# A change to a kernel

A Trainium2 kernel in Tile for eight cores. Each change is traced through the code before it is run; then its result is given, and at the end why.

## The inputs

From the reference program:

~~~python
D_MODEL = 1024
BATCH = 1
SEQ = 512
DEPTH = 1
CONV_CH = 512
CONV_K = 3
N_HEADS = 8
HEAD_DIM = 64
N_KV = 2
HPG = N_HEADS // N_KV
ATTN_W = N_HEADS * HEAD_DIM
KV_W = N_KV * HEAD_DIM
MIX_W = CONV_CH + ATTN_W
CMP_BLOCK = 32
CMP_STRIDE = 16
CMP_HIDDEN = 256
SEL_BLOCK = 64
SEL_TOP = 16
WINDOW = 512
Q_BLOCK = 64
N_GATES = 3 * N_HEADS
PEER_HEADS = 8
PEER_NKEYS = 128
PEER_EXPERTS = PEER_NKEYS * PEER_NKEYS
PEER_DKEY = 256
PEER_TOPK = 16
PEER_CHUNK = 128
EPS = 1e-6
NEG_INF = -1e30
FORCE = 1e4
COL_SIZES = [CONV_CH, CONV_CH, CONV_CH, ATTN_W, KV_W, KV_W, KV_W, KV_W, KV_W, KV_W, N_GATES]
IN_COLS = sum(COL_SIZES)
SPLIT_POINTS = list(np.cumsum(COL_SIZES)[:-1])
kernel_name = "hybrid_conv_nsa_peer_layer"
_drawn_inputs = setup_float32
def setup_float32(seed: int = 0) -> dict:
    key = jax.random.key(0)
    ks = jax.random.split(key, 20)
    f32 = jnp.float32
    nrm = lambda k, shape, sc: jax.random.normal(k, shape, f32) * sc
    L = DEPTH
    return {
        "x": nrm(ks[0], (BATCH, SEQ, D_MODEL), 1.0),
        "ln1": 1.0 + nrm(ks[1], (L, D_MODEL), 0.02),
        "w_in": nrm(ks[2], (L, D_MODEL, IN_COLS), D_MODEL ** -0.5),
        "conv_w": nrm(ks[3], (L, CONV_K, CONV_CH), CONV_K ** -0.5),
        "cmp_pos_k": nrm(ks[4], (L, CMP_BLOCK, HEAD_DIM), 0.1),
        "cmp_pos_v": nrm(ks[5], (L, CMP_BLOCK, HEAD_DIM), 0.1),
        "cmp_k_w1": nrm(ks[6], (L, CMP_BLOCK * HEAD_DIM, CMP_HIDDEN), (CMP_BLOCK * HEAD_DIM) ** -0.5),
        "cmp_k_w2": nrm(ks[7], (L, CMP_HIDDEN, HEAD_DIM), CMP_HIDDEN ** -0.5),
        "cmp_v_w1": nrm(ks[8], (L, CMP_BLOCK * HEAD_DIM, CMP_HIDDEN), (CMP_BLOCK * HEAD_DIM) ** -0.5),
        "cmp_v_w2": nrm(ks[9], (L, CMP_HIDDEN, HEAD_DIM), CMP_HIDDEN ** -0.5),
        "gn_conv": 1.0 + nrm(ks[10], (L, CONV_CH), 0.02),
        "gn_attn": 1.0 + nrm(ks[11], (L, ATTN_W), 0.02),
        "w_out": nrm(ks[12], (L, MIX_W, D_MODEL), MIX_W ** -0.5),
        "ln2": 1.0 + nrm(ks[13], (L, D_MODEL), 0.02),
        "peer_wq": nrm(ks[14], (L, D_MODEL, PEER_HEADS * PEER_DKEY), D_MODEL ** -0.5),
        "peer_subkeys": nrm(ks[15], (L, PEER_HEADS, 2, PEER_NKEYS, PEER_DKEY // 2), (PEER_DKEY // 2) ** -0.5),
        "peer_u": nrm(ks[16], (L, PEER_EXPERTS, D_MODEL), D_MODEL ** -0.5),
        "peer_v": nrm(ks[17], (L, PEER_EXPERTS, D_MODEL), 0.5),
        "ln_f": 1.0 + nrm(ks[18], (D_MODEL,), 0.02),
    }
def setup_float32(seed=0):
    import zlib
    import numpy as np
    out = dict(_drawn_inputs(seed))
    spreads = {}
    factors = {'cmp_pos_k': 2.694, 'ln_f': 2.903}
    for name, (base, spread) in spreads.items():
        noise = np.random.default_rng([zlib.crc32(name.encode()), seed]).standard_normal(out[name].shape)
        drawn = base * np.exp(spread * noise) if base else spread * noise
        out[name] = __import__('jax').numpy.asarray(drawn.astype(out[name].dtype))
    for name, factor in factors.items():
        out[name] = (out[name] * factor).astype(out[name].dtype)
    return out
def setup_inputs():
    return {k: jnp.asarray(v).astype(jnp.bfloat16) for k, v in setup_float32(0).items()}
~~~

## The kernel

This version passes the check below. Parts that the changes do not touch are left out, as marked.

~~~python
import concourse.tile as tile
import concourse.bass as bass
from concourse import mybir
BF = mybir.dt.bfloat16
F32 = mybir.dt.float32
I32 = mybir.dt.int32
U32 = mybir.dt.uint32
AF = mybir.ActivationFunctionType
ALU = mybir.AluOpType
AX = mybir.AxisListType
RG = [list(range(8))]
NEG = -1e30
EPS = 1e-6
GRP = [("kc", 0), ("vc", 64), ("q", 128), ("ch", 192), ("ks", 256), ("cb", 320),
       ("kw", 384), ("cc", 448), ("vs", 512), ("vw", 576)]
def input_shard_spec():
    s8 = ("core_a", "core_b", "hbm")
    return {
        "conv_w": (None, None, s8),
        "peer_wq": (None, None, s8),
        "peer_subkeys": (None, s8, None, None, None),
        "peer_u": (None, s8, None),
        "peer_v": (None, s8, None),
    }
def bc(ap, dim, n):
    a = ap.unsqueeze(dim)
    shp = list(a.shape)
    shp[dim] = n
    return a.to_broadcast(shp)
def kernel(tc, ins, outs):
    nc = tc.nc
    V, S, G, T, SY = nc.vector, nc.scalar, nc.gpsimd, nc.tensor, nc.sync
# ... lines 33 to 43 stand in the diff
    ms_cm = tc.manual_schedule(engines={ET.PE, ET.Activation, ET.DVE, ET.Pool, ET.SP})
    ms_cm.__enter__()
    sb_cm = tc.sbuf_pool(name="sb", bufs=1)
    sb = sb_cm.__enter__()
    ps_cm = tc.psum_pool(name="ps", bufs=1)
    ps = ps_cm.__enter__()
    def pa(shape, dt, name):
        return ps.tile(shape, dt, name=name, tag="pa", bufs=2)
    def pu(shape, dt, name):
        return ps.tile(shape, dt, name=name, tag="pu", bufs=2)
    def pc(shape, dt, name):
        return ps.tile(shape, dt, name=name, tag="pc", bufs=2)
    bigB = sb.tile([128, 8192], BF, name="bigB", tag="B")
    x = bigB[:, 0:4096].rearrange("p (i d) -> p i d", i=4)
    xT = bigB[:, 4096:8192].rearrange("p (k t) -> p k t", k=8)
    ln1r = sb.tile([1, 1024], BF, name="ln1r")
    for i in range(4):
# ... lines 61 to 67 stand in the diff
    src = {"q": 1536 + pid * 64, "ch": pid * 64, "cb": 512 + pid * 64, "cc": 1024 + pid * 64,
           "kc": 2048 + grp * 64, "vc": 2176 + grp * 64, "ks": 2304 + grp * 64,
           "vs": 2432 + grp * 64, "kw": 2560 + grp * 64, "vw": 2688 + grp * 64}
    posn = sb.tile([32, 2, 64], BF, name="posn")
    for n_, (nm, o) in enumerate(GRP):
        SY.dma_start(out=w[:, :, o:o + 64], in_=wi[:, :, bass.ds(src[nm], 64)])
        if n_ == 1:
            for b, pn in enumerate(["cmp_pos_k", "cmp_pos_v"]):
                SY.dma_start(out=posn[:, b, :], in_=ins[pn][0])
    SY.dma_start(out=w[:, :, 640:643], in_=wi[:, :, bass.ds(2816 + pid * 3, 3)])
    w2 = sb.tile([128, 2, 2, 64], BF, name="w2")
    for b, (wn, w2n) in enumerate([("cmp_k_w1", "cmp_k_w2"), ("cmp_v_w1", "cmp_v_w2")]):
        for hf in range(2):
            SY.dma_start(out=w1[b * 64:(b + 1) * 64, hf * 16:hf * 16 + 16],
                         in_=ins[wn][0, hf * 1024:hf * 1024 + 1024].rearrange("(l d) h -> d l h", d=64))
        SY.dma_start(out=w2[:, b], in_=ins[w2n][0].rearrange("(m p) d -> p m d", p=128))
    cw = sb.tile([128, 3], BF, name="cw")
    SY.dma_start(out=cw[64:128, :], in_=ins["conv_w"][0].rearrange("k c -> c k"))
    gnT = sb.tile([128, 8], BF, name="gnT")
    SY.dma_start(out=gnT[0:64, :], in_=ins["gn_attn"][0].rearrange("(r p) -> p r", p=64))
    SY.dma_start(out=gnT[64:128, :], in_=ins["gn_conv"][0].rearrange("(r p) -> p r", p=64))
    ln2T = sb.tile([128, 8], BF, name="ln2T")
    SY.dma_start(out=ln2T[:], in_=ins["ln2"][0].rearrange("(k p) -> p k", p=128))
    xo = sb.tile([64, 1024], BF, name="xo")
    SY.dma_start(out=xo[:], in_=ins["x"][0, bass.ds(pid * 64, 64), :])
    wo = sb.tile([128, 8, 1024], BF, name="wo", tag="C")
    for r in range(0, 8, 4):
        SY.dma_start(out=wo[64:128, r:r + 4, :], in_=ins["w_out"][0, r * 64:r * 64 + 256, :].rearrange("(r p) c -> p r c", p=64))
        SY.dma_start(out=wo[0:64, r:r + 4, :], in_=ins["w_out"][0, 512 + r * 64:512 + r * 64 + 256, :].rearrange("(r p) c -> p r c", p=64))
    wrm = sb.tile([128, 512], BF, name="wrm", tag="mixT")
    V.memset(wrm[:], 0.0)
    onesb = sb.tile([128, 128], BF, name="onesb")
    V.memset(onesb[:], 1.0)
# ... lines 101 to 106 stand in the diff
    vcA = sb.tile([31, 65], BF, name="vcA")
    V.memset(vcA[:], 1.0)
    nmb = sb.tile([128, 2, 4, 65], BF, name="nmb")
    V.memset(nmb[:], 0.0)
    blk1 = sb.tile([128, 128], BF, name="blk1")
    V.memset(blk1[:], 0.0)
    V.memset(blk1[0:64, 0:64], 1.0)
    V.memset(blk1[64:128, 64:128], 1.0)
    zer = sb.tile([128, 128], F32, name="zer")
    V.memset(zer[:], 0.0)
    qTs = [sb.tile([65, 512], BF, name=f"qT{b}") for b in range(2)]
# ... lines 118 to 123 stand in the diff
            T.matmul(pw[:], lhsT=wrm[:, 0:128], rhs=wrm[:], start=True, stop=True)
    spin(4)
    lnp = [pa([128, 512], F32, f"lnp{hf}") for hf in range(2)]
    for hf in range(2):
# ... lines 128 to 135 stand in the diff
    xn = [sb.tile([128, 1024], BF, name=f"xn{i}", tag="us", bufs=4) for i in range(4)]
    def square(i):
        if i != 2:
            S.activation(xn[i][:], x[:, i, :], AF.Square, accum_out=ss[:, i:i + 1])
        else:
            V.scalar_tensor_tensor(out=xn[i][:], in0=x[:, i, :], scalar=1.0, in1=x[:, i, :], op0=ALU.mult, op1=ALU.mult, accum_out=ss[:, i:i + 1])
    def rstd(i):
# ... lines 143 to 174 stand in the diff
    V.tensor_copy(posT[:], ppos[:])
    cmsk = sb.tile([128, 128], BF, name="cmsk")
    G.affine_select(out=cmsk[:], in_=zer[:], pattern=[[-1, 128]], compare_op=ALU.is_ge, fill=NEG, base=0, channel_multiplier=1)
    cmskT = sb.tile([128, 128], BF, name="cmskT")
    G.affine_select(out=cmskT[:], in_=zer[:], pattern=[[1, 128]], compare_op=ALU.is_ge, fill=NEG, base=0, channel_multiplier=-1)
    bmsk = sb.tile([128, 4, 31], BF, name="bmsk")
    G.affine_select(out=bmsk[:], in_=zer[:, 0:124].rearrange("p (i n) -> p i n", i=4), pattern=[[128, 4], [-16, 31]], compare_op=ALU.is_ge, fill=NEG, base=-31, channel_multiplier=1)
    hasc = sb.tile([128, 4], F32, name="hasc")
    G.affine_select(out=hasc[:], in_=onesf[:, 0:4], pattern=[[128, 4]], compare_op=ALU.is_ge, fill=0.0, base=-31, channel_multiplier=1)
    def proj(base):
        p = pa([128, 512], F32, "pp")
        for k in range(8):
            T.matmul(p[:], lhsT=w[:, k, base:base + 128], rhs=xT[:, k, :], start=k == 0, stop=k == 7)
        return p
    H = slice(64, 128)
    p = proj(0)
    bk = sb.tile([128, 32, 31], BF, name="bk", tag="bk")
    win = p[:].rearrange("p (n l) -> p l n", l=16)
    for jh in range(2):
        V.tensor_tensor(out=bk[:, jh * 16:jh * 16 + 16, :], in0=win[:, :, jh:jh + 31], in1=bc(posT[:, jh * 16:jh * 16 + 16], 2, 31), op=ALU.add)
    ch = sb.tile([128, 512], F32, name="ch", tag="ch")
    cb = sb.tile([128, 512], F32, name="cb", tag="cb")
    z = sb.tile([128, 514], F32, name="z", tag="z")
    yv = sb.tile([128, 512], F32, name="yv", tag="yv")
    cwf = sb.tile([128, 3], F32, name="cwf")
    mixT = sb.tile([128, 512], BF, name="mixT", tag="mixT")
    G.memset(z[H, 0:2], 0.0)
    G.tensor_copy(cwf[H, :], cw[H, :])
    p = proj(128)
    V.tensor_scalar(out=qTs[0][0:64, :], in0=p[0:64, :], scalar1=0.125, scalar2=None, op0=ALU.mult)
    S.copy(ch[H, :], p[H, :])
    G.tensor_copy(qTs[1][0:64, :], qTs[0][0:64, :])
# ... lines 207 to 219 stand in the diff
            T.transpose(pn[:, i * 128:(i + 1) * 128], nmb[:, b, i, :], idb[:])
        V.tensor_copy(qTs[b][64:65, :], pn[64:65, :])
    PT = {}
    def sexp(b):
        PTb = sb.tile([128, 4, 512], BF, name="PT", tag="Gs", bufs=2)
        for j in range(4):
            n = 512 - j * 128
            st = (pa if j % 2 else pu)([128, 512], F32, "st")
            T.matmul(st[:, 0:n], lhsT=kTs[b][:, j * 128:(j + 1) * 128], rhs=qTs[b][:, j * 128:512], start=True, stop=False)
# ... lines 229 to 252 stand in the diff
    def hidden(b):
        ph = pc([128, 2, 31], F32, f"ph{b}")
        R_ = slice(b * 64, b * 64 + 64)
        for m in range(2):
            for l in range(32):
                T.matmul(ph[:, m, :], lhsT=w1[R_, l, m * 128:(m + 1) * 128], rhs=bk[R_, l, :], start=l == 0, stop=l == 31)
        phf = ph[:].rearrange("p m n -> p (m n)")
        S.activation(hy[:, b], phf, AF.Square, scale=0.21145928)
        V.tensor_copy(hx[:, b], phf)
        V.scalar_tensor_tensor(out=hy[:, b], in0=hy[:, b], scalar=1.0, in1=hx[:, b], op0=ALU.add, op1=ALU.mult)
# ... lines 263 to 277 stand in the diff
        T.matmul(psc[:, i, :], lhsT=qTs[0][0:64, i * 128:(i + 1) * 128], rhs=kcT[:], start=False, stop=i == 3)
    nmc = sb.tile([128, 4], F32, name="nmc")
    V.tensor_reduce(out=nmc[:], in_=psc[:], axis=AX.X, op=ALU.max, negate=True)
    ec = sb.tile([128, 4, 31], F32, name="ec")
# ... lines 282 to 305 stand in the diff
    pcT = sb.tile([31, 4, 128], BF, name="pcT")
    V.tensor_copy(pcT[:], ptc[:])
# ... lines 308 to 343 stand in the diff
    mg = sb.tile([128, 8, 64], F32, name="mg", tag="lnb")
    V.tensor_tensor(out=mg[:], in0=mixR[:], in1=bc(gn32[:], 2, 64), op=ALU.mult)
    pss = pc([128, 64], F32, "pss")
    for r in range(8):
        T.matmul(pss[:], lhsT=blk1[:], rhs=sq[:, r, :], start=r == 0, stop=r == 7)
    rmx = sb.tile([128, 64], F32, name="rmx")
    V.tensor_scalar(out=rmx[:], in0=pss[:], scalar1=1.0 / 512, scalar2=EPS, op0=ALU.mult, op1=ALU.add)
    S.activation(rmx[:], rmx[:], AF.Ln)
# ... lines 352 to 357 stand in the diff
        T.matmul(hT[:, d, :], lhsT=xo[:, ds_], rhs=idb[0:64, 0:64], start=True, stop=False)
        for r in range(8):
            T.matmul(hT[:, d, :], lhsT=wo[:, r, ds_], rhs=mn[:, r, :], start=False, stop=r == 7)
    sq2 = sb.tile([128, 8, 64], BF, name="sq2", tag="sq")
    S.activation(sq2[:], hT[:], AF.Square)
    hl = sb.tile([128, 8, 64], F32, name="hl", tag="cb")
    V.tensor_tensor(out=hl[:], in0=hT[:], in1=bc(l2f[:], 2, 64), op=ALU.mult)
    ps2 = pc([128, 64], F32, "ps2")
    for d in range(8):
        T.matmul(ps2[:], lhsT=onesb[:], rhs=sq2[:, d, :], start=d == 0, stop=d == 7)
    r2 = sb.tile([128, 64], F32, name="r2")
    V.tensor_scalar(out=r2[:], in0=ps2[:], scalar1=1.0 / 1024, scalar2=EPS, op0=ALU.mult, op1=ALU.add)
    S.activation(r2[:], r2[:], AF.Ln)
# ... lines 371 to 401 stand in the diff
    G.iota(ior[:], pattern=[[1, 16]], base=0, channel_multiplier=0, allow_small_or_imprecise_dtypes=True)
    thr = sb.tile([128, 16], F32, name="thr")
    G.iota(thr[:, 0:5], pattern=[[16, 5]], base=0, channel_multiplier=0, allow_small_or_imprecise_dtypes=True)
    G.iota(thr[:, 5:16], pattern=[[2, 11]], base=80, channel_multiplier=0, allow_small_or_imprecise_dtypes=True)
    selm = sb.tile([128, 4, 64], BF, name="selm")
    G.memset(selm[:], 0.0)
    for c in range(4):
        V.tensor_reduce(out=selm[:, c, c * 16:c * 16 + 16], in_=idb[:].rearrange("p (r t) -> p t r", r=8), axis=AX.X, op=ALU.add)
    Hg = sb.tile([128, 16, 512], BF, name="Hg", tag="B")
    hps = {}
    def experts(e, ks=range(8)):
        if 0 in ks:
            hps[e] = pa([128, 512], F32, "ph")
        for k in ks:
            T.matmul(hps[e][:], lhsT=uT[:, e, k, :], rhs=xav[:, k], start=k == 0, stop=k == 7)
        if 7 in ks:
            S.activation(Hg[:, e, :], hps[e][:], AF.Gelu_apprx_tanh)
    qq = sb.tile([128, 2, 512], BF, name="qq", tag="ch")
    for c in range(2):
        pq = pa([128, 512], F32, "pq")
        for k in range(8):
            T.matmul(pq[:], lhsT=wq[:, k, c * 128:(c + 1) * 128], rhs=xav[:, k], start=k == 0, stop=k == 7)
        (S.copy if c == 0 else V.tensor_copy)(qq[:, c, :], pq[:])
    sc = []
    for i2 in range(2):
        psx = pc([128, 2, 2, 128], F32, "psx")
        for i in range(2):
            for c in range(2):
                ii = i2 * 2 + i
                T.matmul(psx[:, i, c, :], lhsT=qq[:, c, ii * 128:(ii + 1) * 128], rhs=skT[:, c, :], start=True, stop=True)
        sct = sb.tile([128, 2, 2, 128], F32, name="sc", tag="sc", bufs=2)
        S.copy(sct[:], psx[:])
# ... lines 434 to 440 stand in the diff
        tmp = [sb.tile([128, 128], F32, name="tmp", tag="tmp", bufs=2) for _ in range(2)]
        val = [sc[i // 2][:, i % 2, c, :] for c in range(2)]
        for c in range(2):
            V.max(out=sv[:, i, c, 0:8], in_=val[c])
        for c in range(2):
            V.match_replace(out=tmp[c][:], in_to_replace=sv[:, i, c, 0:8], in_values=val[c], imm_value=-3e38)
        for c in range(2):
            V.max(out=sv[:, i, c, 8:16], in_=tmp[c][:])
        for c in range(2):
            V.max_index(out=si[:, i, c, 0:8], in_max=sv[:, i, c, 0:8], in_values=val[c])
        for c in range(2):
            V.max_index(out=si[:, i, c, 8:16], in_max=sv[:, i, c, 8:16], in_values=tmp[c][:])
    cand = sb.tile([128, 4, 102], F32, name="cand", tag="bk")
    V.tensor_tensor(out=cand[:, :, 0:80].rearrange("p i (a b) -> p i a b", a=5), in0=bc(sv[:, :, 0, 0:5], 3, 16), in1=bc(sv[:, :, 1, :], 2, 5), op=ALU.add)
    V.tensor_tensor(out=cand[:, :, 80:102].rearrange("p i (a b) -> p i a b", a=11), in0=bc(sv[:, :, 0, 5:16], 3, 2), in1=bc(sv[:, :, 1, 0:2], 2, 11), op=ALU.add)
    best = sb.tile([128, 4, 16], F32, name="best")
    pos = sb.tile([128, 4, 16], U32, name="pos")
    for i0 in range(0, 4, 2):
        tm2 = [sb.tile([128, 102], F32, name="tm2", tag="tm2", bufs=2) for _ in range(2)]
        for d in range(2):
            V.max(out=best[:, i0 + d, 0:8], in_=cand[:, i0 + d, :])
        for d in range(2):
            V.match_replace(out=tm2[d][:], in_to_replace=best[:, i0 + d, 0:8], in_values=cand[:, i0 + d, :], imm_value=-3e38)
        for d in range(2):
            V.max(out=best[:, i0 + d, 8:16], in_=tm2[d][:])
        for d in range(2):
            V.max_index(out=pos[:, i0 + d, 0:8], in_max=best[:, i0 + d, 0:8], in_values=cand[:, i0 + d, :])
        for d in range(2):
            V.max_index(out=pos[:, i0 + d, 8:16], in_max=best[:, i0 + d, 8:16], in_values=tm2[d][:])
# ... lines 470 to 472 left out
    V.tensor_tensor(out=eg[:], in0=best[:], in1=best[:, :, 0:1].to_broadcast([128, 4, 16]), op=ALU.subtract)
    S.activation(eg[:], eg[:], AF.Exp)
    sif = sb.tile([128, 4, 2, 16], F32, name="sif")
    V.tensor_copy(sif[:], si[:])
    ds1 = sb.tile([128, 4, 16], F32, name="ds1")
    V.tensor_copy(ds1[:, :, 0:1], sif[:, :, 0, 0:1])
    V.tensor_tensor(out=ds1[:, :, 1:16], in0=sif[:, :, 0, 1:16], in1=sif[:, :, 0, 0:15], op=ALU.subtract)
    pf = sb.tile([128, 4, 16], F32, name="pf")
    V.tensor_copy(pf[:], pos[:])
    m14 = sb.tile([128, 4, 16], U32, name="m14")
    mf = sb.tile([128, 4, 16], F32, name="mf")
    V.tensor_scalar(out=mf[:], in0=pf[:], scalar1=80.0, scalar2=14.0, op0=ALU.is_lt, op1=ALU.mult)
    V.tensor_scalar(out=m14[:], in0=mf[:], scalar1=1.0, scalar2=None, op0=ALU.add)
    V.tensor_tensor(out=m14[:], in0=pos[:], in1=m14[:], op=ALU.bitwise_and)
    r2f = sb.tile([128, 4, 16], F32, name="r2f")
    V.tensor_copy(r2f[:], m14[:])
    def lookup(v, pp, cmpv, op, tab):
        oh = sb.tile([128, 4, 16, 16], F32, name="oh", tag="xl")
        ohv = oh[:].rearrange("p i k r -> p (i k) r")
        V.tensor_tensor(out=ohv, in0=bc(pp[:].rearrange("p i k -> p (i k)"), 2, 16), in1=bc(cmpv[:], 1, 64), op=op)
        V.tensor_tensor(out=oh[:], in0=oh[:], in1=bc(tab, 2, 16), op=ALU.mult)
        V.tensor_reduce(out=rt[:, :, v, :], in_=oh[:], axis=AX.X, op=ALU.add)
    rs3 = sb.tile([16, 3, 512], BF, name="rs3", tag="z")
    def send(v):
        prt = pc([16, 512], BF, "prt")
        for i in range(4):
            T.transpose(prt[:, i * 128:(i + 1) * 128], rt[:, i, v, :], idb[:])
        V.tensor_copy(rs3[:, v, :], prt[:])
    lookup(0, pf, thr, ALU.is_ge, ds1[:])
    V.tensor_reduce(out=zg[:], in_=eg[:], axis=AX.X, op=ALU.add)
    V.reciprocal(zg[:], zg[:])
# ... lines 504 to 525 stand in the diff
        Ah = sb.tile([128, 128, 16], BF, name="Ah", tag="us", bufs=4)
        ts_ = slice(c * 16, c * 16 + 16)
        V.tensor_tensor(out=Bh[:], in0=iotT[:], in1=bc(rr[:, 1, ts_], 1, 128), op=ALU.is_equal)
        V.tensor_tensor(out=Ah[:], in0=iotT[:], in1=bc(rr[:, 0, ts_], 1, 128), op=ALU.is_equal)
        V.tensor_tensor(out=Ah[:], in0=Ah[:], in1=bc(rr[:, 2, ts_], 1, 128), op=ALU.mult)
        oneh[c] = (Bh, Ah)
    Gss = {}
    def gates(c, part):
        Bh, Ah = oneh[c]
        if part == 0:
            Gss[c] = sb.tile([128, 8, 16, 16], BF, name="Gs", tag="Gs", bufs=2)
        Gs = Gss[c]
        for t4 in (part * 2, part * 2 + 1):
            pg = pc([128, 4, 128], F32, "pg")
            for t in range(4):
                T.matmul(pg[:, t, :], lhsT=Bh[:, :, t4 * 4 + t], rhs=Ah[:, :, t4 * 4 + t], start=True, stop=True)
            S.copy(Gs[:, :, :, t4 * 4:t4 * 4 + 4].rearrange("p s i t -> p t (s i)"), pg[:])
        if part == 1:
            collective(Gr[:, c], Gs[:].rearrange("p s i t -> p s (i t)"), rearrange="R p S f -> S p R f")
    Acs = {}
    def gated(c):
        ts_ = slice(c * 16, c * 16 + 16)
        Acs[c] = sb.tile([128, 16, 8, 16], BF, name="Ac", tag="Ac", bufs=2)
        V.tensor_tensor(out=Acs[c][:], in0=Gr[:, c].rearrange("p r (i t) -> p i r t", i=16),
                        in1=Hg[:].rearrange("p i (r t) -> p i r t", r=8)[:, :, :, ts_], op=ALU.mult)
    Ys = {}
    def values(c, hf, es=range(16)):
        if 0 in es:
            if hf == 0:
                Ys[c] = sb.tile([128, 1024], BF, name="Y", tag="sc", bufs=2)
            Ys[c, hf] = pu([128, 512], F32, "pyt")
        pyt = Ys[c, hf]
        for e in es:
            T.matmul(pyt[:], lhsT=Acs[c][:, e].rearrange("p r t -> p (r t)"), rhs=vt[:, e, hf * 512:(hf + 1) * 512], start=e == 0, stop=e == 15)
        if 15 in es:
            (V.tensor_copy if hf == 0 else S.copy)(Ys[c][:, hf * 512:(hf + 1) * 512], pyt[:])
    def add(c, hf):
        T.matmul(hp[hf][:], lhsT=selm[:, c, :], rhs=Yr[:, c, hf * 512:(hf + 1) * 512], start=False, stop=c == 3, skip_group_check=True)
    SEND = "R (S t) f -> S (R t) f"
    onehots(0)
    experts(9)
    experts(10)
# ... lines 568 to 578 stand in the diff
    Yr = sb.tile([128, 4, 1024], BF, name="Yr", tag="xa")
    yr = sb.tile([64, 8, 1024], BF, name="yr", tag="U")
    gated(0)
    onehots(2)
    gated(1)
# ... lines 584 to 599 stand in the diff
    add(1, 0)
# ... lines 601 to 606 stand in the diff
    ss3 = sb.tile([64, 2], F32, name="ss3")
    hlf = sb.tile([64, 1024], F32, name="hlf", tag="xl")
    jk3 = sb.tile([64, 1024], BF, name="jk3", tag="yv")
    yo = sb.tile([64, 1024], BF, name="yo")
    def norm():
        for hf in range(2):
            S.activation(jk3[:, hf * 512:(hf + 1) * 512], hp[hf][:], AF.Square, accum_out=ss3[:, hf:hf + 1])
        for hf in range(2):
            V.tensor_tensor(out=hlf[:, hf * 512:(hf + 1) * 512], in0=hp[hf][:], in1=lnfb[:, hf * 512:(hf + 1) * 512], op=ALU.mult)
        V.tensor_tensor(out=ss3[:, 0:1], in0=ss3[:, 0:1], in1=ss3[:, 1:2], op=ALU.add)
        V.tensor_scalar(out=ss3[:, 0:1], in0=ss3[:, 0:1], scalar1=1.0 / 1024, scalar2=EPS, op0=ALU.mult, op1=ALU.add)
        S.activation(ss3[:, 0:1], ss3[:, 0:1], AF.Ln)
        S.activation(ss3[:, 0:1], ss3[:, 0:1], AF.Exp, scale=-0.5)
        V.tensor_scalar(out=yo[:, 0:512], in0=hlf[:, 0:512], scalar1=ss3[:, 0:1], scalar2=None, op0=ALU.mult)
        S.activation(yo[:, 512:1024], hlf[:, 512:1024], AF.Copy, scale=ss3[:, 0:1])
# ... lines 622 to 637 stand in the diff
    SY.dma_start(out=outv[48:64], in_=yr[48:64])
    ps_cm.__exit__(None, None, None)
    sb_cm.__exit__(None, None, None)
    ms_cm.__exit__(None, None, None)
    lp.__exit__(None, None, None)
~~~

## The check

Each version is built for the chip and then run in the instruction-level simulator with its race detector on. The run must end, and the outputs must be finite and agree with the reference within bounds. A version can fail by a data race, a semaphore race, a deadlock, NaN or inf, wrong values, a read of memory that it has not written, or a refusal by the build. The simulator fills memory that was never written with NaN and refuses most reads of bytes that still belong to an earlier tile. Tile gives a tile its slot at its first write; tiles of one tag take their slots in the order in which the code first writes them, while other ready work may be reordered; a deadlock over slots is found when the kernel is built.

## Change 1, to the kernel above

~~~diff
--- before.py
+++ after.py
@@ -33,11 +33,19 @@
     pid = nc.partition_id()
     grp = pid // 4
     S.preload_act_table_set("natural_log_exp_and_others")
+    block = []
+    def enter(*outs, n=1):
+        cm = tc.collective(replica_groups=RG, shared_outs=list(outs), sems=n)
+        block[:] = [cm, cm.__enter__()]
+        return block[1]
+    def leave():
+        block[0].__exit__(None, None, None)
     def collective(out, in_, **pat):
-        with tc.collective(replica_groups=RG, shared_outs=[out], sems=1) as cc:
-            (sem,) = cc.sems
-            inc = cc.remote_dma_broadcast_einops(out, in_, remote_sem=sem, **pat)
-            cc.wait_inc(sem, inc, acquire=[out])
+        cc = block[1]
+        (sem,) = cc.sems
+        inc = cc.remote_dma_broadcast_einops(out, in_, remote_sem=sem, **pat)
+        cc.wait_inc(sem, inc, acquire=[out])
+        leave()
     lp = nc.allow_low_precision(reason="sums of small integers, exact in bf16")
     lp.__enter__()
     ET = mybir.EngineType
@@ -61,7 +69,7 @@
         SY.dma_start(out=x[:, i, :], in_=ins["x"][0, i * 128:(i + 1) * 128, :])
         if i == 0:
             SY.dma_start(out=ln1r[:], in_=ins["ln1"][:, :])
-    bigA = sb.tile([128, 8 * 644 + 32 * 256], BF, name="bigA", tag="A")
+    bigA = sb.tile([128, 16384], BF, name="bigA")
     w = bigA[:, 0:8 * 644].rearrange("p (k c) -> p k c", k=8)
     w1 = bigA[:, 8 * 644:8 * 644 + 32 * 256].rearrange("p (l h) -> p l h", l=32)
     wi = ins["w_in"][0].rearrange("(k p) c -> p k c", p=128)
@@ -101,6 +109,8 @@
     idb = sb.tile([128, 128], BF, name="idb")
     onesf = sb.tile([128, 128], F32, name="onesf")
     V.memset(onesf[:], 1.0)
+    idf = sb.tile([128, 128], F32, name="idf")
+    G.affine_select(out=idf[:], in_=onesf[:], pattern=[[-1, 128]], compare_op=ALU.is_equal, fill=0.0, base=0, channel_multiplier=1)
     G.affine_select(out=idb[:], in_=onesf[:], pattern=[[-1, 128]], compare_op=ALU.is_equal, fill=0.0, base=0, channel_multiplier=1)
     vvA = sb.tile([128, 4, 2, 65], BF, name="vvA")
     V.memset(vvA[:], 1.0)
@@ -118,6 +128,8 @@
     kTs = [sb.tile([65, 512], BF, name=f"kT{b}") for b in range(2)]
     for b in range(2):
         V.memset(kTs[b][64:65, :], 1.0)
+    mixR = sb.tile([128, 8, 64], BF, name="mixR")
+    enter(mixR[:])
     pw = pc([128, 512], F32, "pw")
     def spin(n):
         for _ in range(n):
@@ -128,8 +140,8 @@
         T.matmul(lnp[hf][:], lhsT=onesb[0:1, :], rhs=ln1r[:, hf * 512:(hf + 1) * 512], start=True, stop=True)
     lnb = sb.tile([128, 1024], BF, name="lnb", tag="lnb")
     for hf in range(2):
-        S.copy(lnb[:, hf * 512:(hf + 1) * 512], lnp[hf][:])
-    spin(8)
+        V.tensor_copy(lnb[:, hf * 512:(hf + 1) * 512], lnp[hf][:])
+    spin(9)
     ss = sb.tile([128, 4], F32, name="ss")
     rs = sb.tile([128, 4], F32, name="rs")
     xl = sb.tile([128, 1024], F32, name="xl", tag="xl")
@@ -143,32 +155,42 @@
         V.tensor_scalar(out=rs[:, i:i + 1], in0=ss[:, i:i + 1], scalar1=1.0 / 1024, scalar2=EPS, op0=ALU.mult, op1=ALU.add)
         S.activation(rs[:, i:i + 1], rs[:, i:i + 1], AF.Ln)
         S.activation(rs[:, i:i + 1], rs[:, i:i + 1], AF.Exp, scale=-0.5)
+    def scaled(i):
+        V.scalar_tensor_tensor(out=xn[i][:], in0=x[:, i, :], scalar=rs[:, i:i + 1], in1=lnb[:], op0=ALU.mult, op1=ALU.mult)
     def turn_x(i):
         pt = pu([128, 8, 128], BF, "ptx")
         for k in range(8):
             T.transpose(pt[:, k, :], xn[i][:, k * 128:(k + 1) * 128], idb[:])
-        V.tensor_copy(xT[:, 0:5, i * 128:(i + 1) * 128], pt[:, 0:5, :])
-        S.copy(xT[:, 5:8, i * 128:(i + 1) * 128], pt[:, 5:8, :])
+        return pt
+    def keep_x(i, pt, split):
+        t_ = slice(i * 128, (i + 1) * 128)
+        if split:
+            V.tensor_copy(xT[:, 0:split, t_], pt[:, 0:split, :])
+        S.copy(xT[:, split:8, t_], pt[:, split:8, :])
     G.tensor_tensor(out=xl[:], in0=x[:, 1, :], in1=lnb[:], op=ALU.mult)
     square(0)
     square(1)
     rstd(0)
     square(2)
-    V.scalar_tensor_tensor(out=xn[0][:], in0=x[:, 0, :], scalar=rs[:, 0:1], in1=lnb[:], op0=ALU.mult, op1=ALU.mult)
     square(3)
+    scaled(0)
     rstd(1)
     rstd(2)
+    S.activation(xn[1][:], xl[:], AF.Copy, scale=rs[:, 1:2])
     rstd(3)
-    S.activation(xn[1][:], xl[:], AF.Copy, scale=rs[:, 1:2])
-    turn_x(0)
-    spin(2)
-    V.scalar_tensor_tensor(out=xn[2][:], in0=x[:, 2, :], scalar=rs[:, 2:3], in1=lnb[:], op0=ALU.mult, op1=ALU.mult)
-    turn_x(1)
-    V.scalar_tensor_tensor(out=xn[3][:], in0=x[:, 3, :], scalar=rs[:, 3:4], in1=lnb[:], op0=ALU.mult, op1=ALU.mult)
-    spin(2)
-    turn_x(2)
-    spin(2)
-    turn_x(3)
+    scaled(2)
+    p0 = turn_x(0)
+    spin(1)
+    keep_x(0, p0, 0)
+    p1 = turn_x(1)
+    spin(1)
+    scaled(3)
+    keep_x(1, p1, 4)
+    p2 = turn_x(2)
+    spin(1)
+    keep_x(2, p2, 5)
+    p3 = turn_x(3)
+    keep_x(3, p3, 5)
     posT = sb.tile([128, 32], F32, name="posT")
     ppos = pc([128, 32], BF, "ppos")
     T.transpose(ppos[:], posn[:].rearrange("l b d -> l (b d)"), idb[0:32, 0:32])
@@ -207,13 +229,12 @@
     p = proj(256)
     V.tensor_copy(kTs[0][0:64, :], p[0:64, :])
     S.copy(cb[H, :], p[H, :])
-    def smax(b):
-        for i in range(4):
-            n = (i + 1) * 128
-            s_ = ps.tile([128, 512], F32, name="s_", tag=f"h{i % 2}", bufs=1)
-            T.matmul(s_[:, 0:n], lhsT=qTs[0][0:64, i * 128:n], rhs=kTs[b][0:64, 0:n], start=True, stop=False)
-            T.matmul(s_[:, i * 128:n], lhsT=idb[:], rhs=cmsk[:], start=False, stop=True)
-            V.tensor_reduce(out=nmb[:, b, i, 64:65], in_=s_[:, 0:n], axis=AX.X, op=ALU.max, negate=True)
+    def smax(b, i):
+        n = (i + 1) * 128
+        s_ = ps.tile([128, 512], F32, name="s_", tag=f"h{i % 2}", bufs=1)
+        T.matmul(s_[:, 0:n], lhsT=qTs[0][0:64, i * 128:n], rhs=kTs[b][0:64, 0:n], start=True, stop=False)
+        T.matmul(s_[:, i * 128:n], lhsT=idb[:], rhs=cmsk[:], start=False, stop=True)
+        V.tensor_reduce(out=nmb[:, b, i, 64:65], in_=s_[:, 0:n], axis=AX.X, op=ALU.max, negate=True)
     def smaxT(b):
         pn = pc([65, 512], BF, "pn")
         for i in range(4):
@@ -229,24 +250,6 @@
             T.matmul(st[:, 0:128], lhsT=idb[:], rhs=cmskT[:], start=False, stop=True)
             PT[b, j] = PTb[:, j]
             S.activation(PT[b, j][:, 0:n], st[:, 0:n], AF.Exp)
-    p = proj(384)
-    smax(0)
-    V.tensor_copy(kTs[1][0:64, :], p[0:64, :])
-    V.tensor_tensor(out=z[H, 2:514], in0=p[H, :], in1=ch[H, :], op=ALU.mult)
-    gts = sb.tile([128, 4, 3], F32, name="gts")
-    for i2 in range(2):
-        pv = pa([128, 2, 131], F32, "pv")
-        for i in range(2):
-            for k in range(8):
-                T.matmul(pv[:, i, :], lhsT=xT[:, k, (i2 * 2 + i) * 128:(i2 * 2 + i + 1) * 128], rhs=w[:, k, 512:643], start=k == 0, stop=k == 7)
-        S.copy(vvA[:, i2 * 2:i2 * 2 + 2, :, 0:64], pv[:, :, 0:128].rearrange("p i (b d) -> p i b d", b=2))
-        S.activation(gts[:, i2 * 2:i2 * 2 + 2, :], pv[:, :, 128:131], AF.Exp, scale=-1.0)
-    S.activation(yv[H, :], z[H, 2:514], AF.Copy, scale=cwf[H, 2:3])
-    smaxT(0)
-    smax(1)
-    sexp(0)
-    S.activation(gts[:], gts[:], AF.Ln, bias=onesf[:, 0:1])
-    S.activation(gts[:], gts[:], AF.Exp, scale=-1.0)
     hx = sb.tile([128, 2, 62], F32, name="hx")
     hy = sb.tile([128, 2, 62], F32, name="hy")
     hid = sb.tile([128, 2, 2, 31], BF, name="hid")
@@ -263,15 +266,39 @@
         S.activation(hy[:, b], hy[:, b], AF.Exp, scale=-1.5957691216057308)
         S.activation(hy[:, b], hy[:, b], AF.Ln, bias=onesf[:, 0:1])
         S.activation(hy[:, b], hy[:, b], AF.Exp, scale=-1.0)
+    def hidden_out(b):
         V.tensor_tensor(out=hid[:, b].rearrange("p m n -> p (m n)"), in0=hx[:, b], in1=hy[:, b], op=ALU.mult)
-    smaxT(1)
+    gts = sb.tile([128, 4, 3], F32, name="gts")
+    def vproj(i2):
+        pv = pa([128, 2, 131], F32, "pv")
+        for i in range(2):
+            for k in range(8):
+                T.matmul(pv[:, i, :], lhsT=xT[:, k, (i2 * 2 + i) * 128:(i2 * 2 + i + 1) * 128], rhs=w[:, k, 512:643], start=k == 0, stop=k == 7)
+        S.copy(vvA[:, i2 * 2:i2 * 2 + 2, :, 0:64], pv[:, :, 0:128].rearrange("p i (b d) -> p i b d", b=2))
+        S.activation(gts[:, i2 * 2:i2 * 2 + 2, :], pv[:, :, 128:131], AF.Exp, scale=-1.0)
+    smax(0, 0)
+    smax(0, 1)
+    p = proj(384)
+    V.tensor_copy(kTs[1][0:64, :], p[0:64, :])
+    smax(0, 2)
+    smax(0, 3)
+    V.tensor_tensor(out=z[H, 2:514], in0=p[H, :], in1=ch[H, :], op=ALU.mult)
     hidden(0)
-    sexp(1)
+    smax(1, 0)
+    smax(1, 1)
+    smaxT(0)
+    hidden_out(0)
+    smax(1, 2)
+    smax(1, 3)
+    hidden(1)
+    sexp(0)
     pk = pc([64, 31], F32, "pk")
     for m in range(2):
         T.matmul(pk[:], lhsT=w2[:, 0, m, :], rhs=hid[:, 0, m, :], start=m == 0, stop=m == 1)
     kcT = sb.tile([64, 31], BF, name="kcT")
     V.tensor_copy(kcT[:], pk[:])
+    smaxT(1)
+    hidden_out(1)
     psc = pc([128, 4, 31], F32, "psc")
     T.matmul(psc[:].rearrange("p i n -> p (i n)"), lhsT=idb[:], rhs=bmsk[:].rearrange("p i n -> p (i n)"), start=True, stop=False)
     for i in range(4):
@@ -282,24 +309,12 @@
     V.tensor_tensor(out=ec[:], in0=psc[:], in1=bc(nmc[:], 2, 31), op=ALU.add)
     pcb = sb.tile([128, 4, 31], BF, name="pcb")
     S.activation(pcb[:], ec[:], AF.Exp)
-    hidden(1)
-    V.tensor_tensor(out=gts[:, :, 0], in0=gts[:, :, 0], in1=hasc[:], op=ALU.mult)
-    rz = sb.tile([128, 4, 3], F32, name="rz")
-    ot = [sb.tile([128, 2, 2, 64], F32, name=f"ot{g}") for g in range(2)]
-    osw = sb.tile([128, 4, 64], F32, name="osw")
-    ob = sb.tile([128, 4, 64], BF, name="ob")
-    for g in range(2):
-        po = ps.tile([128, 2, 2, 65], F32, name="po", tag=f"h{g}", bufs=1)
-        for ii in range(2):
-            i = g * 2 + ii
-            for b in range(2):
-                for j in range(i + 1):
-                    T.matmul(po[:, ii, b, :], lhsT=PT[b, j][:, (i - j) * 128:(i - j + 1) * 128], rhs=vvA[:, j, b, :], start=j == 0, stop=j == i)
-        gs = slice(g * 2, g * 2 + 2)
-        V.reciprocal(rz[:, gs, 1:3], po[:, :, :, 64])
-        V.tensor_tensor(out=rz[:, gs, 1:3], in0=rz[:, gs, 1:3], in1=gts[:, gs, 1:3], op=ALU.mult)
-        V.tensor_tensor(out=ot[g][:], in0=po[:, :, :, 0:64], in1=bc(rz[:, gs, 1:3], 3, 64), op=ALU.mult)
-        G.tensor_tensor(out=osw[:, gs, :], in0=ot[g][:, :, 0, :], in1=ot[g][:, :, 1, :], op=ALU.add)
+    vproj(0)
+    sexp(1)
+    vproj(1)
+    S.activation(gts[:], gts[:], AF.Ln, bias=onesf[:, 0:1])
+    S.activation(gts[:], gts[:], AF.Exp, scale=-1.0)
+    S.activation(yv[H, :], z[H, 2:514], AF.Copy, scale=cwf[H, 2:3])
     ptc = pc([31, 4, 128], BF, "ptc")
     for i in range(4):
         T.transpose(ptc[:, i, :], pcb[:, i, :], idb[:])
@@ -308,36 +323,78 @@
     pvc = pc([31, 64], F32, "pvc")
     for m in range(2):
         T.matmul(pvc[:], lhsT=hid[:, 1, m, :], rhs=w2[:, 1, m, :], start=m == 0, stop=m == 1)
-    S.copy(vcA[:, 0:64], pvc[:])
-    poc = pa([128, 4, 65], F32, "poc")
-    for i in range(4):
-        T.matmul(poc[:, i, :], lhsT=pcT[:, i, :], rhs=vcA[:], start=True, stop=True)
-    V.reciprocal(rz[:, :, 0], poc[:, :, 64])
-    V.tensor_tensor(out=rz[:, :, 0], in0=rz[:, :, 0], in1=gts[:, :, 0], op=ALU.mult)
+    V.tensor_copy(vcA[:, 0:64], pvc[:])
+    V.tensor_tensor(out=gts[:, :, 0], in0=gts[:, :, 0], in1=hasc[:], op=ALU.mult)
+    V.scalar_tensor_tensor(out=yv[H, :], in0=z[H, 1:513], scalar=cwf[H, 1:2], in1=yv[H, :], op0=ALU.mult, op1=ALU.add)
+    V.scalar_tensor_tensor(out=yv[H, :], in0=z[H, 0:512], scalar=cwf[H, 0:1], in1=yv[H, :], op0=ALU.mult, op1=ALU.add)
+    G.tensor_tensor(out=mixT[H, :], in0=yv[H, :], in1=cb[H, :], op=ALU.mult)
+    rz = sb.tile([128, 4, 3], F32, name="rz")
+    ot = [sb.tile([128, 2, 2, 64], F32, name=f"ot{g}") for g in range(2)]
+    osw = sb.tile([128, 4, 64], F32, name="osw")
+    ob = sb.tile([128, 4, 64], BF, name="ob")
+    pos_ = []
+    for g in range(2):
+        po = ps.tile([128, 2, 2, 65], F32, name="po", tag=f"h{g}", bufs=1)
+        for ii in range(2):
+            i = g * 2 + ii
+            for b in range(2):
+                for j in range(i + 1):
+                    T.matmul(po[:, ii, b, :], lhsT=PT[b, j][:, (i - j) * 128:(i - j + 1) * 128], rhs=vvA[:, j, b, :], start=j == 0, stop=j == i)
+        if g == 0:
+            poc = pa([128, 4, 65], F32, "poc")
+            for i in range(4):
+                T.matmul(poc[:, i, :], lhsT=pcT[:, i, :], rhs=vcA[:], start=True, stop=True)
+            V.reciprocal(rz[:, :, 0], poc[:, :, 64])
+            V.tensor_tensor(out=rz[:, :, 0], in0=rz[:, :, 0], in1=gts[:, :, 0], op=ALU.mult)
+        gs = slice(g * 2, g * 2 + 2)
+        V.reciprocal(rz[:, gs, 1:3], po[:, :, :, 64])
+        V.tensor_tensor(out=rz[:, gs, 1:3], in0=rz[:, gs, 1:3], in1=gts[:, gs, 1:3], op=ALU.mult)
+        V.tensor_tensor(out=ot[g][:], in0=po[:, :, :, 0:64], in1=bc(rz[:, gs, 1:3], 3, 64), op=ALU.mult)
+        V.tensor_tensor(out=osw[:, gs, :], in0=ot[g][:, :, 0, :], in1=ot[g][:, :, 1, :], op=ALU.add)
     pto = pc([64, 4, 128], BF, "pto")
     for i in range(4):
         V.scalar_tensor_tensor(out=ob[:, i, :], in0=poc[:, i, 0:64], scalar=rz[:, i, 0:1], in1=osw[:, i, :], op0=ALU.mult, op1=ALU.add)
         T.transpose(pto[:, i, :], ob[:, i, :], idb[:])
-    V.scalar_tensor_tensor(out=yv[H, :], in0=z[H, 1:513], scalar=cwf[H, 1:2], in1=yv[H, :], op0=ALU.mult, op1=ALU.add)
-    V.scalar_tensor_tensor(out=yv[H, :], in0=z[H, 0:512], scalar=cwf[H, 0:1], in1=yv[H, :], op0=ALU.mult, op1=ALU.add)
-    G.tensor_tensor(out=mixT[H, :], in0=yv[H, :], in1=cb[H, :], op=ALU.mult)
-    S.copy(mixT[0:64, :], pto[:].rearrange("p i t -> p (i t)"))
+        if i % 2:
+            S.copy(mixT[0:64, (i - 1) * 128:(i + 1) * 128], pto[:, i - 1:i + 1, :].rearrange("p i t -> p (i t)"))
     gn32 = sb.tile([128, 8], F32, name="gn32")
     l2f = sb.tile([128, 8], F32, name="l2f")
     G.tensor_copy(gn32[:], gnT[:])
     G.tensor_copy(l2f[:], ln2T[:])
-    mixR = sb.tile([128, 8, 64], BF, name="mixR")
+    ua = bigA[:].rearrange("p (e d) -> p e d", e=16)
+    vt = ua
+    def load_u(e, src="peer_u"):
+        SY.dma_start(out=ua[:, e:e + 2, :], in_=ins[src][0, e * 128:(e + 2) * 128, :].rearrange("(i p) d -> p i d", p=128))
+    def turn_u(e):
+        pt = pu([128, 8, 128], BF, "ptu")
+        for k in range(8):
+            T.transpose(pt[:, k, :], ua[:, e, k * 128:(k + 1) * 128], idb[:])
+        return pt
+    def keep_u(e, pt, split):
+        if split:
+            S.copy(uT[:, e, 0:split], pt[:, 0:split])
+        if split < 8:
+            V.tensor_copy(uT[:, e, split:8], pt[:, split:8])
+    for e in range(0, 8, 2):
+        load_u(e)
+    uT = sb.tile([128, 16, 8, 128], BF, name="uT", tag="U")
+    us_ = []
+    for e in range(4):
+        us_.append(turn_u(e))
+        if e >= 1:
+            keep_u(e - 1, us_[e - 1], 3)
     collective(mixR[:], mixT[:].rearrange("p (s t) -> p s t", s=8), rearrange="R p S t -> S p R t")
-    ua = sb.tile([128, 16, 1024], BF, name="ua", tag="A")
+    keep_u(3, us_[3], 3)
+    xa = sb.tile([128, 8, 512], BF, name="xa", tag="xa")
+    enter(xa[:])
     wq = sb.tile([128, 8, 256], BF, name="wq")
     sk = sb.tile([128, 2, 128], BF, name="sk")
     lnfb = sb.tile([64, 1024], BF, name="lnfb")
     G.tensor_copy(wq[0:1, 0, 0:1], mixR[0:1, 0, 0:1])
     SY.dma_start(out=wq[:], in_=ins["peer_wq"][0].rearrange("(k p) c -> p k c", p=128))
     SY.dma_start(out=sk[:], in_=ins["peer_subkeys"][0, 0].rearrange("c n d -> n c d"))
-    def load_u(e):
-        SY.dma_start(out=ua[:, e:e + 2, :], in_=ins["peer_u"][0, e * 128:(e + 2) * 128, :].rearrange("(i p) d -> p i d", p=128))
-    for e in range(0, 8, 2):
+    SY.dma_start(out=lnfb[:], in_=bc(ins["ln_f"][:], 0, 64))
+    for e in range(8, 16, 2):
         load_u(e)
     sq = sb.tile([128, 8, 64], BF, name="sq", tag="sq")
     S.activation(sq[:], mixR[:], AF.Square)
@@ -352,6 +409,7 @@
     S.activation(rmx[:], rmx[:], AF.Exp, scale=-0.5)
     mn = sb.tile([128, 8, 64], BF, name="mn")
     V.tensor_tensor(out=mn[:], in0=mg[:], in1=bc(rmx[:], 1, 8), op=ALU.mult)
+    spin(2)
     hT = pa([128, 8, 64], F32, "hT")
     for d in range(8):
         ds_ = slice(d * 128, (d + 1) * 128)
@@ -371,31 +429,25 @@
     S.activation(r2[:], r2[:], AF.Exp, scale=-0.5)
     xnT = sb.tile([128, 8, 64], BF, name="xnT")
     V.tensor_tensor(out=xnT[:], in0=hl[:], in1=bc(r2[:], 1, 8), op=ALU.mult)
-    xa = sb.tile([128, 8, 512], BF, name="xa", tag="xa")
-    collective(xa[:], xnT[:].rearrange("p k t -> p (k t)"), repeat="R p f -> S p R f")
-    xav = xa[:].rearrange("p r (k t) -> p k r t", k=8)
+    hTs = sb.tile([128, 8, 64], F32, name="hTs", tag="yv")
+    S.copy(hTs[:], hT[:])
     hp = [ps.tile([64, 512], F32, name=f"hp{hf}", tag=f"h{hf}", bufs=1) for hf in range(2)]
-    for hf in range(2):
-        T.matmul(hp[hf][:], lhsT=idb[0:64, 0:64], rhs=xo[:, hf * 512:(hf + 1) * 512], start=True, stop=False)
-        for r in range(8):
-            T.matmul(hp[hf][:], lhsT=mn[:, r, :], rhs=wo[:, r, hf * 512:(hf + 1) * 512], start=False, stop=r == 7)
+    for d in range(8):
+        T.transpose(hp[d // 4][:, (d % 4) * 128:(d % 4 + 1) * 128], hTs[:, d, :], idf[:])
     skT = sb.tile([128, 2, 128], BF, name="skT")
     psk = pc([128, 2, 128], BF, "psk")
     for c in range(2):
         T.transpose(psk[:, c, :], sk[:, c, :], idb[:])
     V.tensor_copy(skT[:], psk[:])
-    uT = sb.tile([128, 16, 8, 128], BF, name="uT", tag="U")
-    def turn_u(e, copy):
-        pt = pu([128, 8, 128], BF, "ptu")
-        for k in range(8):
-            T.transpose(pt[:, k, :], ua[:, e, k * 128:(k + 1) * 128], idb[:])
-        copy(uT[:, e], pt[:])
-    for e in range(8):
-        turn_u(e, V.tensor_copy if e % 2 == 0 else S.copy)
-    G.tensor_copy(ua[0:1, 8:16, 0:1], xa[0:1, 0, 0:8])
-    for e in range(8, 16, 2):
-        load_u(e)
-    SY.dma_start(out=lnfb[:], in_=bc(ins["ln_f"][:], 0, 64))
+    for e in range(4, 8):
+        keep_u(e, turn_u(e), 3)
+    collective(xa[:], xnT[:].rearrange("p k t -> p (k t)"), repeat="R p f -> S p R f")
+    xav = xa[:].rearrange("p r (k t) -> p k r t", k=8)
+    rr = sb.tile([128, 3, 64], BF, name="rr")
+    enter(rr[:])
+    G.tensor_copy(ua[0:1, 0:8, 0:1], xa[0:1, 0, 0:8])
+    for e in range(0, 8, 2):
+        load_u(e, "peer_v")
     iotT = sb.tile([128, 128, 16], BF, name="iotT")
     G.iota(iotT[:], pattern=[[1, 128], [0, 16]], base=0, channel_multiplier=0, allow_small_or_imprecise_dtypes=True)
     ior = sb.tile([128, 16], F32, name="ior")
@@ -434,7 +486,9 @@
         sc.append(sct)
     for e in range(7):
         experts(e)
-        turn_u(8 + e, S.copy)
+        keep_u(8 + e, turn_u(8 + e), 8)
+        if e % 2:
+            load_u(7 + e, "peer_v")
     sv = sb.tile([128, 4, 2, 16], F32, name="sv")
     si = sb.tile([128, 4, 2, 16], U32, name="si")
     for i in range(4):
@@ -504,22 +558,21 @@
     V.tensor_tensor(out=rt[:, :, 2, :], in0=eg[:], in1=bc(zg[:], 2, 16), op=ALU.mult)
     lookup(1, r2f, ior, ALU.is_equal, sif[:, :, 1, :])
     experts(7)
-    turn_u(15, S.copy)
+    keep_u(15, turn_u(15), 8)
+    load_u(14, "peer_v")
     send(0)
     send(2)
     experts(8)
     send(1)
-    rr = sb.tile([128, 3, 64], BF, name="rr")
-    with tc.collective(replica_groups=RG, shared_outs=[rr[:]], sems=1) as cc:
-        (sem,) = cc.sems
-        inc = 0
-        for v in range(3):
-            inc += cc.remote_dma_broadcast_einops(rr[:, v, :], rs3[:, v, :], remote_sem=sem, rearrange="R k (S t) -> S (R k) t")
-        cc.wait_inc(sem, inc, acquire=[rr[:]])
-    vt = sb.tile([128, 16, 1024], BF, name="vt", tag="A")
-    for e in range(0, 16, 2):
-        SY.dma_start(out=vt[:, e:e + 2, :], in_=ins["peer_v"][0, e * 128:(e + 2) * 128, :].rearrange("(i p) d -> p i d", p=128))
+    cc = block[1]
+    (sem,) = cc.sems
+    inc = 0
+    for v in range(3):
+        inc += cc.remote_dma_broadcast_einops(rr[:, v, :], rs3[:, v, :], remote_sem=sem, rearrange="R k (S t) -> S (R k) t")
+    cc.wait_inc(sem, inc, acquire=[rr[:]])
+    leave()
     Gr = sb.tile([128, 4, 8, 256], BF, name="Gr", tag="C")
+    enter(Gr[:, 0])
     oneh = {}
     def onehots(c):
         Bh = sb.tile([128, 128, 16], BF, name="Bh", tag="us", bufs=4)
@@ -568,11 +621,13 @@
     experts(11)
     gates(0, 0)
     gates(0, 1)
+    enter(Gr[:, 1])
     onehots(1)
     experts(12)
     experts(13)
     gates(1, 0)
     gates(1, 1)
+    enter(Gr[:, 2])
     experts(14)
     experts(15)
     S.preload_act_table_set("natural_log_exp_and_others")
@@ -584,16 +639,20 @@
     values(0, 0)
     gates(2, 0)
     gates(2, 1)
+    enter(Yr[:, 0])
     values(0, 1)
     onehots(3)
     gated(2)
     collective(Yr[:, 0], Ys[0][:], rearrange=SEND)
+    enter(Gr[:, 3])
     gates(3, 0)
     gates(3, 1)
+    enter(Yr[:, 1])
     values(1, 0)
     values(1, 1)
     gated(3)
     collective(Yr[:, 1], Ys[1][:], rearrange=SEND)
+    enter(Yr[:, 2])
     add(0, 0)
     add(0, 1)
     values(2, 0)
@@ -601,6 +660,7 @@
     add(1, 1)
     values(2, 1)
     collective(Yr[:, 2], Ys[2][:], rearrange=SEND)
+    cc = enter(yr[0:48], Yr[:, 3, 0:512], n=2)
     values(3, 0, range(8))
     add(2, 0)
     add(2, 1)
@@ -622,16 +682,18 @@
     norm()
     values(3, 0, range(8, 16))
     outv = outs[0][0].rearrange("(r q) d -> q r d", q=64)
-    with tc.collective(replica_groups=RG, shared_outs=[yr[0:48], Yr[:, 3, 0:512]], sems=2) as cc:
-        s0, s1 = cc.sems
-        i0 = cc.remote_dma_broadcast_einops(yr[0:48], yo[0:48, :], remote_sem=s0, repeat="R p f -> S p R f")
-        i1 = cc.remote_dma_broadcast_einops(Yr[:, 3, 0:512], Ys[3][:, 0:512], remote_sem=s1, rearrange=SEND)
-        cc.wait_inc(s1, i1, acquire=[Yr[:, 3, 0:512]])
-        cc.wait_inc(s0, i0, acquire=[yr[0:48]])
+    s0, s1 = cc.sems
+    i0 = cc.remote_dma_broadcast_einops(yr[0:48], yo[0:48, :], remote_sem=s0, repeat="R p f -> S p R f")
+    i1 = cc.remote_dma_broadcast_einops(Yr[:, 3, 0:512], Ys[3][:, 0:512], remote_sem=s1, rearrange=SEND)
+    cc.wait_inc(s1, i1, acquire=[Yr[:, 3, 0:512]])
+    cc.wait_inc(s0, i0, acquire=[yr[0:48]])
+    leave()
+    enter(Yr[:, 3, 512:1024])
     SY.dma_start(out=outv[0:48], in_=yr[0:48])
     values(3, 1)
     add(3, 0)
     collective(Yr[:, 3, 512:1024], Ys[3][:, 512:1024], rearrange=SEND)
+    enter(yr[48:64])
     add(3, 1)
     norm()
     collective(yr[48:64], yo[48:64, :], repeat="R p f -> S p R f")
~~~

### Trace

1. The hunks, in order.
- `enter`/`leave` split a collective into an early opening and a late transfer, with one open block kept in `block`.
- `bigA` becomes [128, 16384] BF with its own tag; `ua` and `vt` become views of it.
- `idf`, a [128,128] F32 identity, is added.
- `mixR` is allocated earlier and `enter(mixR[:])` opens its block.
- The `lnb` copy goes to V, and `spin` counts change.
- `turn_x` splits into `turn_x`/`keep_x` (tag `pu`).
- `smax` is per tile (tags h0, h1); `hidden_out`, `vproj` and the attention order are rearranged.
- `peer_u` loads and the first `turn_u` calls move ahead of the mix collective.
- `spin(2)` is added after `mn`.
- `hp` is no longer filled by matmuls over `xo` and `wo`, but by eight fp32 transposes of `hTs` (tag `yv`).
- `peer_v` streams into `ua` as rows free up.
- Later collectives are opened early.

2. Blocks: does each `collective` meet its own open block? The sequence is mixR, xa, rr, Gr0, Gr1, Gr2, Yr0, Gr3, Yr1, Yr2, (yr[0:48], Yr3 first half, n=2), Yr3 second half, yr[48:64]. Each transfer ends in `leave()` before the next `enter`. `gates(2, 1)` closes Gr2 before `enter(Yr[:, 0])`, and `gates(3, 1)` closes Gr3 before `enter(Yr[:, 1])`. Thirteen openings meet thirteen closings, each with the matching output.

3. Opened buffers on reused tags. `Gr` (tag C) follows `wo`, last read by the `hT` matmuls. `Yr` (tag xa) follows `xa`, last read by `experts(15)`, which precedes it. `yr` (tag U) follows `uT`, also last read there. No opening precedes the last printed reader of its slot.

4. `bigA`: does an early `peer_u` load overwrite weights still needed? `w` covers columns 0..5151 and `w1` 5152..13343. `load_u(0)` to `load_u(6)` write columns 0..8191 after `proj`, `hidden` and `vproj` are written in the code, on the same tile, so Tile records the write-after-read. Columns 13344..16383 are written first by `load_u(12)` and `load_u(14)`, before any turn reads them.

5. `peer_v` into `ua`. Rows 0..7 load after `keep_u(e, turn_u(e), 3)` for e up to 7. In the loop e=1 loads rows 8,9 after turns 8 and 9; e=3 loads 10,11; e=5 loads 12,13. Row 14 loads after `turn_u(15)`, and row 14 was turned at e=6. All sixteen rows are present before `values(0, 0)`.

6. `pu` slots (2). p0 is kept before p2 is turned, p1 before p3. In the `us_` loop, turn 2 follows keep 0 and turn 3 follows keep 1; keep 3 follows the collective. No third live tile arises. With split 0, `keep_x` copies all eight k-blocks by S.

7. `spin(2)` after `mn` uses `pw`, a `pc` tile first written by `spin(4)`. Does holding it block `pc`? Two slots exist; `pw` now keeps one while ppos, ph, pn, pk, psc, ptc, pvc, pto and pss pass through the other. Each of these is read out by V or S before PE needs the next: `psc` by `nmc` and `ec`, `ptc` by `pcT`, `pto` by `S.copy`. One slot suffices if slots come from a free pool; a strict rotation would block, but nothing printed shows that policy. The suspicion remains small.

8. `pto`: S reads columns 0..255 while PE transposes later columns of that bank. Tile orders same-bank pairs of two engines, so no collision.

9. `hTs` and shapes. `hTs` is [128,8,64] F32, 2048 bytes, the size of `yv`, whose last reader is the G product into `mixT`. Each transpose takes [128,64] with a 128x128 `idf` and gives [64,128] F32, matching `hp[d // 4][:, (d % 4) * 128:...]`. `idf` is written at the start by G. Operands are legal, and the values are h in token-major form, the residual the old matmuls built.

10. Accumulation onto `hp`. `hp[0]` is [64,512] F32, exactly one 2 KiB bank. Its writers are now d=0..3, columns 0..127, 128..255, 256..383, 384..511. Then `add(0, 0)` runs with `start=False` and must add to all 512 columns. Are the written-bits set on all 512? The Trainium skill, on the PSUM page, states that a `first_mm` matmul clears the bits over the whole bank in the written quadrants, then sets only its own columns; an fp32 transpose sets its own.

11. By hand, with each transpose starting its own group: after d=0 bits are set on 0..127. d=1 clears the bank and sets 128..255; d=2 leaves 256..383; d=3 leaves 384..511. The data of d=0..2 stay, their bits clear. `hp[1]` ends the same way with d=4..7.

12. If instead the transposes carried no `first_mm`, bits left by `po` in tags h0 and h1, columns 0..259, would make d=0 and others add to old `po` data. The call sets no flag in the printed code; neither setting makes the four writes equal to one start over 512 columns.

13. `add(0, 0)`: columns 384..511 give h plus the expert sum; columns 0..383 have clear bits and are overwritten by the expert part of chunk 0 alone. `add(1, 0)` and `add(2, 0)` then accumulate on that. The matmul writes all 64 partitions, so the residual of three quarters of each half is lost for every token. `skip_group_check=True` silences the group check only. The old code began with one `start=True` matmul over 512 columns, so its bits were all set.

14. `norm()` reads `hp`, squares it and scales by `lnfb`. A missing residual of order one changes outputs far beyond rounding; all values are finite.

15. Weighing: the `pw` hold is possible trouble at build time only under a rotation of slots. The `hp` bits are lost on every schedule, since PE writes in issue order. The forecast is finite but wrong output; the remaining doubt is the flag a transpose carries and how the simulator clears it.

Verdict before the run: it gives wrong values (chance of passing: 30 in 100).

### Result

The version deadlocked.

~~~text
concourse.bass_interp.DeadlockException: Deadlock detected!
Tile mixT_315 (needed by I-650, InstTensorTensor from kernel.py::330) is waiting for a slot of tag 'mixT' (without tag= or offset=, a tile's tag is its name) of pool 'sb' (bufs=1); all of that tag's slots are held by wrm_153.
If the tiles on a line above must be live at the same time, raise bufs= for their tag or give some of them another tag.
Core 0, ins I-700, InstMatmult from kernel.py::357 deadlocked waiting for instruction I-698, InstTensorCopy from kernel.py::359 to complete in instruction I-700
Core 0, ins I-702, InstMatmult from kernel.py::357 deadlocked waiting for instruction I-698, InstTensorCopy from kernel.py::359 to complete in instruction I-702
Core 0, ins I-702, InstMatmult from kernel.py::357 deadlocked waiting for instruction I-700, InstMatmult from kernel.py::357 to start in instruction I-702
Core 0, ins I-703, InstTensorCopy from kernel.py::359 deadlocked waiting for instruction I-700, InstMatmult from kernel.py::357 to complete in instruction I-703
Core 0, ins I-703, InstTensorCopy from kernel.py::359 deadlocked waiting for instruction I-702, InstMatmult from kernel.py::357 to complete in instruction I-703
Core 0, ins I-703, InstTensorCopy from kernel.py::359 deadlocked waiting for instruction I-698, InstTensorCopy from kernel.py::359 to start in instruction I-703
Core 0, ins I-706, InstTensorCopy from kernel.py::362 deadlocked waiting for instruction I-650, InstTensorTensor from kernel.py::330 to start in instruction I-706
Core 0, ins I-707, InstTensorCopy from kernel.py::363 deadlocked waiting for instruction I-706, InstTensorCopy from kernel.py::362 to start in instruction I-707
Core 0, ins I-714, InstMatmult from kernel.py::371 deadlocked waiting for instruction I-702, InstMatmult from kernel.py::357 to start in instruction I-714
Core 0, ins I-715, InstMatmult from kernel.py::371 deadlocked waiting for instruction I-714, InstMatmult from /
~~~

## Trying a fix

The message names `mixT_315` as waiting, at I-650, for the one slot of tag `mixT`, held by `wrm_153`. I-650 is `G.tensor_tensor(out=mixT[H, :], ...)`. `wrm` carries `tag="mixT"`, and `spin` reads it. The added `spin(2)` after `mn` is therefore its last use. But `manual_schedule` keeps PE in written order, so that spin stands behind the `pss` matmuls, which read `sq`, made from `mixR`, and `mixR` is filled by the collective that sends `mixT`: the slot would be freed only behind the write that waits for it. The other lines, up to where the message is cut, are queued work behind I-650 and the `mixT` copy at 359. This repair keeps `wrm` alive through that spin and off the `mixT` slot. Tag `yo` serves: `yo` is first written in `norm`, after every spin, and its 2048 bytes hold `wrm`'s 1024, so the pool does not grow and the added warm-up stays.

~~~diff
--- before.py
+++ after.py
@@ -103,5 +103,5 @@
         SY.dma_start(out=wo[64:128, r:r + 4, :], in_=ins["w_out"][0, r * 64:r * 64 + 256, :].rearrange("(r p) c -> p r c", p=64))
         SY.dma_start(out=wo[0:64, r:r + 4, :], in_=ins["w_out"][0, 512 + r * 64:512 + r * 64 + 256, :].rearrange("(r p) c -> p r c", p=64))
-    wrm = sb.tile([128, 512], BF, name="wrm", tag="mixT")
+    wrm = sb.tile([128, 512], BF, name="wrm", tag="yo")
     V.memset(wrm[:], 0.0)
     onesb = sb.tile([128, 128], BF, name="onesb")
~~~

`mixT` is then alone in its slot, and `yo` waits only for matmuls far ahead of it. `pw` still holds one `pc` slot until the spin, but the message lists no waiting `pc` tile and the queues had reached `pto`. The larger risk is the one in steps 10 to 13: if each fp32 transpose into `hp` clears the bank's written-bits, three quarters of the residual is lost and the values come out wrong. Chance of passing: 57 in 100.

The patched version gave wrong values.

~~~text
AssertionError: relative error 9.794083e-01 > 2e-2
assert 0.9794083011519154 < 0.02
~~~

### A second try, on top of the first

The first fault is gone: the run now ends, and the fault it hid shows as relative error 0.979 against 0.02. Steps 10, 11 and 13 found it: four `T.transpose` calls fill each one-bank `hp` tile. Each transpose clears the written-bits of the whole bank and sets its own 128 columns, so after d=3 or d=7 only columns 384 to 511 are marked. `add(0, 0)` and `add(0, 1)`, with `start=False`, overwrite the other 384 columns, and h is lost there. The repair has to leave all 512 columns marked and holding h. A zero matmul of `wrm` with `start=True` over each half marks them; fp32 matmuls of `hTs` by `idf` with `start=False` then add h. This keeps the cheaper source `hTs`, and follows the pattern of `psc`. The other tiles filled by several transposes are never accumulated onto.

~~~diff
--- before.py
+++ after.py
@@ -433,6 +433,8 @@
     S.copy(hTs[:], hT[:])
     hp = [ps.tile([64, 512], F32, name=f"hp{hf}", tag=f"h{hf}", bufs=1) for hf in range(2)]
+    for hf in range(2):
+        T.matmul(hp[hf][:], lhsT=wrm[:, 0:64], rhs=wrm[:], start=True, stop=False)
     for d in range(8):
-        T.transpose(hp[d // 4][:, (d % 4) * 128:(d % 4 + 1) * 128], hTs[:, d, :], idf[:])
+        T.matmul(hp[d // 4][:, (d % 4) * 128:(d % 4 + 1) * 128], lhsT=hTs[:, d, :], rhs=idf[:], start=False, stop=d % 4 == 3)
     skT = sb.tile([128, 2, 128], BF, name="skT")
     psk = pc([128, 2, 128], BF, "psk")
~~~

After the two opening matmuls every column of both banks is marked and zero, so the eight products add h and the later `add` calls add the expert part to it. `wrm` is now read a little later, still before `norm` first writes `yo`, so no slot cycle returns. Risks are a group check that dislikes fp32 products after a bf16 opening, and a second cause of the large error; the traced order of loads and copies shows none. Chance of passing: 84 in 100.

The patched version passed the check.

The run confirms the two patches together: no slot cycle, values within bounds; the patched version was not run on a chip. They cure both faults. The transposes into `hp` are given up for fp32 products and two zero matmuls. "This keeps the cheaper source `hTs`" was not timed. "Each transpose clears the written-bits" is a reading the error of 0.979 fits but does not single out. A tag of its own for `wrm` would also break the cycle.

## Why change 1 failed

The rule that decides the deadlock: a tag with one slot holds one live tile, which is the message's part, and a tile keeps its slot until its last use, here the read by the added spin, has run. Before the change the last `spin(2)` stood between `turn_x(2)` and `turn_x(3)`, ahead of the first write of `mixT`; that order protected the shared tag.

The second fault falls under the rule of step 10: a later matmul with `start=False` adds only where the written-bits are still set, and a write that opens a group clears them over its whole bank. Before the change one `start=True` matmul per `hp[hf]` covered all 512 columns, and every later write into the bank had `start=False`.

On a chip. The build stops while the instructions are being ordered, so no program exists and nothing reaches a chip.

The trace in hindsight. Step 7 went wrong. It asked of the added `spin(2)` only "Does holding it block `pc`?" and traced the output `pw`, never the operand `wrm`. Step 3 looked at reused tags only for buffers opened by `enter`. The printed `tag="mixT"` on `wrm` and on `mixT`, beside the new call after `mn`, showed the cycle before the run.

Step 15 weighed trouble at build time only through `pw`, so its verdict of a run that ends with wrong values was false for this version. That forecast came true once the slot was mended: steps 10, 11 and 13 had found the second fault, and the patched version, with one `start=True` matmul over all 512 columns of each `hp[hf]`, passes. Which flag a transpose carries is not printed, and the runs do not settle it.

Step 12 also miscounts. By the PSUM page each starting `po` group clears the whole bank's bits in its quadrants, so after the last group only columns 195..259 are set, not 0..259. Without `first_mm` the transpose of d=0 would therefore overwrite; those of d=1 and d=2, and of d=5 and d=6 in `hp[1]`, would add to old `po` data.

Step 8's ordering claim agrees with the message, in which a later `pto` transpose waits for the `S.copy`.

To carry over. When a call is added late, check the tags of the tiles it reads as well as of those it writes: if such a tile shares a one-slot tag with a later tile, the new last read must not depend on that later tile. When a PSUM bank that is accumulated onto later is filled in pieces, check that the written-bits of every piece are still set at the end.
